# Two-layer transformer trunk with MoBA and MLA attention and gated FFN

A Trainium2 kernel in Tile, and a series of changes to it. Each change is traced through the code, then its result is given.

The kernel streams 370 weight units through three `raw` slots, splits each piece into high and low F32R parts, and consumes one piece per numbered quantum of TensorE matmuls into PSUM banks. Norms, head rotations, softmax steps, transposes and evacuations are attached to quanta with `at(q, f, ...)`, which runs them after quantum q's matmuls, or with `first`, which runs them before. Work attached to one quantum runs in the order in which it was registered. The pools run under `tc.manual_schedule()`, so the order in which the quanta emit instructions is the order of the code, and Tile derives its waits and its slot hand-overs from that order. Attention outputs are kept in `oT`, feed the output projection, and the residual in `xT` then feeds the next norm and the FFN.

## The inputs

The reference program's inputs, by name, type and shape:

~~~text
x: float32 [1, 256, 2048]
attn_norm: float32 [2, 2048]
ffn_norm: float32 [2, 2048]
moba_wq: float32 [1, 2048, 2048]
moba_wk: float32 [1, 2048, 2048]
moba_wv: float32 [1, 2048, 2048]
moba_gq: float32 [1, 128]
moba_gk: float32 [1, 128]
moba_wo: float32 [1, 2048, 2048]
mla_wq_a: float32 [1, 2048, 512]
mla_g_qa: float32 [1, 512]
mla_wq_b: float32 [1, 512, 3072]
mla_wkv_a: float32 [1, 2048, 576]
mla_g_kva: float32 [1, 512]
mla_wkv_b: float32 [1, 512, 4096]
mla_g_qn: float32 [1, 128]
mla_g_kn: float32 [1, 128]
mla_g_qr: float32 [1, 64]
mla_g_kr: float32 [1, 64]
mla_wo: float32 [1, 2048, 2048]
swa_wq: float32 [0, 2048, 2048]
swa_wk: float32 [0, 2048, 256]
swa_wv: float32 [0, 2048, 256]
swa_gq: float32 [0, 64]
swa_gk: float32 [0, 64]
swa_sinks: float32 [0, 32]
swa_wo: float32 [0, 2048, 2048]
diff_wq: float32 [0, 2048, 2048]
diff_wk: float32 [0, 2048, 2048]
diff_wv: float32 [0, 2048, 2048]
diff_gq: float32 [0, 128]
diff_gk: float32 [0, 128]
diff_lq1: float32 [0, 128]
diff_lk1: float32 [0, 128]
diff_lq2: float32 [0, 128]
diff_lk2: float32 [0, 128]
diff_g_sub: float32 [0, 256]
diff_wo: float32 [0, 2048, 2048]
ffn_w_gate: float32 [2, 2048, 5632]
ffn_w_up: float32 [2, 2048, 5632]
ffn_conv_w: float32 [2, 3, 5632]
ffn_conv_b: float32 [2, 5632]
ffn_w_down: float32 [2, 5632, 2048]
~~~

## The kernel

This version passes the check below. Parts that the changes do not touch are left out, as marked.

~~~python
import math
from contextlib import ExitStack
import numpy as np
import concourse.bass as bass
import concourse.tile as tile
from concourse import mybir
from concourse._compat import with_exitstack
F32 = mybir.dt.float32
F32R = mybir.dt.float32r
BF16 = mybir.dt.bfloat16
AF = mybir.ActivationFunctionType
ALU = mybir.AluOpType
PSUM = bass.MemoryType.PSUM
P = 128
S = 256
D = 2048
NT = S // P
KD = D // P
H = 16
DFF = 5632
NF = DFF // P
EPS = 1e-6
NEG = -1e30
MOBA_SCALE = 128 ** -0.5
MLA_SCALE = 192 ** -0.5
KVN = 288
C_AN, C_FN, C_GQA, C_GKVA, C_GQN, C_GKN, C_CW = 0, 32, 64, 68, 72, 73, 74
C_CB = C_CW + 6 * NF
C_END = C_CB + 2 * NF
T_MC, T_MS, T_LC, T_LS = 0, 64, 128, 256
T_END = 384
G_Q, G_K, G_QR, G_KR = 0, 128, 256, 320
G_END = 384
AHEAD_UNITS = 3
PAIRS = 3
AHEAD_PIECES = 4
WO_OPEN = 8
def halves(o):
    return o.rearrange("p (t s) -> p t s", t=2)
def woven(o):
    return o.rearrange("p t s -> p s t")
def unwoven(o):
    return o.rearrange("p (s t) -> p t s", t=2)
MLA_WEIGHTS = {"k": "mla_wkn", "q": "mla_wqn", "v": "mla_wv", "r": "mla_wqr"}
MLA_ORDER = [
# ... lines 46 to 48 left out
class Stream:
    def __init__(self, nc, raw_pool, part_pool, units, by_two):
        self.by_two = by_two
        self.nc, self.raw_pool, self.part_pool = nc, raw_pool, part_pool
        self.units = units
        self.pieces = [(u, i, n) for u, (_, k, n) in enumerate(units) for i in range(k)]
        self.raw, self.parts = {}, {}
        self.loaded = self.split_to = 0
    def load(self, upto):
        while self.loaded < min(upto, len(self.units)):
            u = self.loaded
            src, k, n = self.units[u]
            t = self.raw_pool.tile([P, 4 * 512], F32, name="raw")
            self.nc.sync.dma_start(t[:, : k * n], src)
            self.raw[u] = t
            self.loaded += 1
    def begin(self, load_x):
        ends = (2, 2, 3, 4, 6, 6, 8, 8, 10, 10, 13, 16)
        load_x(0, 1)
        at = 1
        for u in range(AHEAD_UNITS):
            src, k, n = self.units[u]
            self.raw[u] = t = self.raw_pool.tile([P, 4 * 512], F32, name="raw")
            for i in range(k):
                queue = self.nc.scalar if u == i == 0 else self.nc.sync
                queue.dma_start(t[:, i * n : (i + 1) * n], src[:, i * n : (i + 1) * n])
                end = ends[u * k + i]
                if end > at:
                    load_x(at, end)
                    at = end
        self.loaded = AHEAD_UNITS
    def split(self, upto):
        while self.split_to < min(upto, len(self.pieces)):
            i = self.split_to
            u, j, n = self.pieces[i]
            self.load(u + AHEAD_UNITS)
            k = 2 if i % 2 == 0 and self.by_two(i) else 1
            if i % 2 == 0:
                self.pair = [
                    self.part_pool.tile([P, 2 * 512], F32R, name=name) for name in ("whi", "wlo")
                ]
            w = self.raw[u][:, j * n : (j + k) * n]
            hi, lo = (t[:, i % 2 * 512 : (i % 2 + k) * 512] for t in self.pair)
            if n < 512:
                w = w.rearrange("p (c s) -> p c s", s=n // 2)
# ... lines 94 to 102 left out
            self.split_to += k
    def take(self, i):
        return self.parts.pop(i)
@with_exitstack
def trunk(ctx: ExitStack, tc: tile.TileContext, a, out):
    nc = tc.nc
    const = ctx.enter_context(tc.tile_pool(name="const", bufs=1))
    keep = ctx.enter_context(tc.tile_pool(name="keep", bufs=1))
    raw_pool = ctx.enter_context(tc.tile_pool(name="raw", bufs=AHEAD_UNITS))
    part_pool = ctx.enter_context(tc.tile_pool(name="parts", bufs=PAIRS))
    small = ctx.enter_context(tc.tile_pool(name="small", bufs=4))
    ps_acc = ctx.enter_context(tc.tile_pool(name="ps_acc", bufs=4, space=PSUM))
    ps_tp = ctx.enter_context(tc.tile_pool(name="ps_tp", bufs=2, space=PSUM))
    ps_sc = ctx.enter_context(tc.tile_pool(name="ps_sc", bufs=2, space=PSUM))
    ctx.enter_context(tc.manual_schedule())
    mm = nc.tensor.matmul
    def units_of(name, n=512):
        w = a[name]
        return [(w[u], w.shape[2] // n, n) for u in range(w.shape[0])]
    def grouped(name, per, g):
        return units_of(name)[g * per : (g + 1) * per]
# ... lines 124 to 131 left out
    units += units_of("mla_wq_a")
    for kind, g in MLA_ORDER:
        units += grouped(MLA_WEIGHTS[kind], 1, g)
    units += units_of("mla_wo")
    units += units_of("ffn_gu1")
    units += units_of("ffn_down1")
    assert len(units) == 370
    def by_two(i):
        return 24 <= i < 4 * 48 or 4 * 196 <= i < 4 * 222
    ws = Stream(nc, raw_pool, part_pool, units, by_two)
    att = ExitStack()
    att_pool = att.enter_context(tc.tile_pool(name="att", bufs=2))
    xT = keep.tile([P, KD, S], F32, name="xT")
    par = const.tile([P, C_END], F32, name="par")
    ones = const.tile([P, 1], F32, name="ones")
    nc.gpsimd.memset(ones, 1.0)
    zeros = const.tile([P, 512], BF16, name="zeros")
    nc.vector.memset(zeros, 0.0)
    idle = ps_sc.tile([P, 512], F32, name="sc")
    for _ in range(10):
        mm(idle, zeros[:, :P], zeros, start=True, stop=True)
    warm = const.tile([P, 1], F32, name="warm")
    nc.scalar.activation(warm, ones, AF.Square)
    nc.sync.dma_start(par[:, :C_CW], a["par"][:, :C_CW])
    ws.begin(lambda j0, j1: nc.sync.dma_start(xT[:, j0:j1, :], a["xT"][:, j0:j1, :]))
    tab = const.tile([P, T_END], F32, name="tab")
    gains = const.tile([P, G_END], F32, name="gains")
    head_gain = const.tile([P, 2], F32, name="head_gain")
    turned_tab = const.tile([P, 2, 2 * NT, 32], F32, name="turned_tab")
    def load_constants():
        nc.sync.dma_start(par[:, C_CW:], a["par"][:, C_CW:])
        nc.sync.dma_start(tab, a["tab"])
        for off, name in (
            (G_Q, "moba_gq"), (G_K, "moba_gk"), (G_QR, "mla_g_qr"), (G_KR, "mla_g_kr"),
        ):
            src = a[name]
            n = src.shape[1]
            nc.sync.dma_start(
                gains[:, off : off + n],
                bass.AP(tensor=src.tensor, offset=src.offset, ap=[[0, P], [1, n]]),
            )
        for i, name in enumerate(("moba_gq", "moba_gk")):
            src = a[name]
            nc.sync.dma_start(
                head_gain[:, i : i + 1],
                bass.AP(tensor=src.tensor, offset=src.offset, ap=[[1, P], [1, 1]]),
            )
    def gained(dst, c, sn, rot, off):
        g = gains[:, off : off + rot]
        hf = rot // 2
        def over(s):
            return s[:, None, :].to_broadcast([P, NT, s.shape[1]])
        tc_ = tab[:, c : c + NT * rot].rearrange("p (t r) -> p t r", t=NT)
        ts_ = tab[:, sn : sn + NT * rot].rearrange("p (t r) -> p t r", t=NT)
        nc.vector.tensor_tensor(dst[:, :NT], tc_, over(g), op=ALU.mult)
        nc.vector.tensor_tensor(dst[:, NT:, :hf], ts_[:, :, :hf], over(g[:, hf:]), op=ALU.mult)
        nc.vector.tensor_tensor(dst[:, NT:, hf:], ts_[:, :, hf:], over(g[:, :hf]), op=ALU.mult)
    def moba_gains():
        nc.gpsimd.memset(head_gain[:32, :], 1.0)
        for i, off in enumerate((G_Q, G_K)):
            gained(turned_tab[:, i], T_MC, T_MS, 32, off)
    ident = const.tile([P, P], F32, name="ident")
    nc.gpsimd.memset(ident, 0.0)
# ... lines 195 to 198 left out
    mhalf = const.tile([P, 16], F32, name="mhalf")
    nc.gpsimd.memset(mhalf, -0.5)
    mask = const.tile([P, 3 * P], F32, name="mask")
# ... lines 202 to 209 left out
    def at(q, f, *args):
        side.setdefault(q, []).append((f, args))
    def first(q, f, *args):
        ahead.setdefault(q, []).append((f, args))
    def add(f, *args):
        quanta.append((f, args))
        return len(quanta) - 1
    def tok_major(state, lhs, kt, k_last, t_hi, t_lo, n):
        if kt == 0:
            state["acc"] = [ps_acc.tile([P, 512], F32, name="acc") for _ in range(NT)]
        src = lhs()
        def product(t, part):
            w = halves(t_lo if part == 1 else t_hi)[:, :, : n // 2]
            mm(
                state["acc"][t][:, :n], src[:, kt, t, int(part == 2)], woven(w),
                start=kt == 0 and part == 0, stop=kt == k_last and part == 2,
            )
# ... lines 227 to 232 left out
    def open_bank(state):
        state["acc"] = ps_acc.tile([P, 512], F32, name="acc")
# ... lines 235 to 262 left out
    class Norm:
        def __init__(self, gain_col, spread):
            self.gain_col, self.spread = gain_col, spread
            self.h, self.sq, self.kept = None, {}, None
        def high(self, j):
            if self.h is None:
                t = keep.tile([P, KD * 2 * S], F32R, name="h")
                self.h = t.rearrange("p (k t a s) -> p k t a s", k=KD, t=NT, a=2)
            g = par[:, self.gain_col + j : self.gain_col + j + 1]
            nc.scalar.activation(self.h[:, j, :, 0], halves(xT[:, j, :]), AF.Copy, scale=g)
        def low(self, j):
            g = par[:, self.gain_col + j : self.gain_col + j + 1]
            hi, lo = self.h[:, j, :, 0], self.h[:, j, :, 1]
            nc.vector.scalar_tensor_tensor(
                lo, halves(xT[:, j, :]), g, hi.bitcast(F32), op0=ALU.mult, op1=ALU.subtract
            )
        def scaled(self, j):
            self.high(j)
            self.low(j)
        def square(self, j):
            if j == 0:
                self.acc = small.tile([P, S], F32, name="nacc", bufs=1)
                nc.scalar.activation(self.acc, xT[:, j, :], AF.Square)
            else:
                self.sq[j] = small.tile([P, S], F32, name="nsq", bufs=3)
                nc.scalar.activation(self.sq[j], xT[:, j, :], AF.Square)
        def total(self, j):
            if j:
                nc.vector.tensor_tensor(self.acc, self.acc, self.sq.pop(j), op=ALU.add)
        def squares4(self, i):
            t = att_pool.tile([P, 4, S], F32, name=f"sq4{min(i, 1)}", bufs=1)
            nc.scalar.activation(t, xT[:, 4 * i : 4 * i + 4, :], AF.Square)
            if i == 0:
                self.acc4 = t
            self.sq4 = t
        def total4(self, i):
# ... lines 299 to 301 left out
            self.acc = small.tile([P, S], F32, name="nacc", bufs=1)
# ... lines 303 to 305 left out
            )
        def plan(self, q, j):
            at(q, self.high, j)
            at(q, self.square, j)
            at(q + 1, self.low, j)
            at(q + 1, self.total, j)
        def now(self, j):
            self.high(j)
            self.square(j)
            self.low(j)
            self.total(j)
        def sums(self):
            self.rstd = column_rstd(self.acc, 1.0 / D, self.kept)
        def rows(self):
            self.rstd_b = spread_rows(self.rstd) if self.spread else None
    def column_rstd(acc, inv_n, kept=None):
        st = ps_tp.tile([P, 512], F32, name="tp")
        for t in range(NT):
            mm(st[:, t : t + 1], acc[:, t * P : (t + 1) * P], ones, start=True, stop=True)
        ms = small.tile([P, NT], F32, name="ms")
        nc.vector.tensor_scalar(ms, st[:, :NT], inv_n, EPS, op0=ALU.mult, op1=ALU.add)
        r = small.tile([P, NT], F32, name="rstd")
        nc.gpsimd.tensor_tensor(r, ms, mhalf[:, :NT], op=ALU.pow)
        if kept is not None:
            for f, o in kept:
                nc.vector.tensor_scalar(o, ms, EPS / (f * f), None, op0=ALU.mult)
        return r
    def spread_rows(r):
        pb = ps_tp.tile([P, 512], F32, name="tp")
        for t in range(NT):
            nc.tensor.transpose(
                pb[:, t * P : (t + 1) * P], r[:, t : t + 1].to_broadcast([P, P]), ident
            )
        rb = small.tile([P, S], F32, name="rstd_b", bufs=1)
        nc.scalar.copy(rb, pb[:, :S])
        return rb
    def residual(state, j, half):
        x = halves(xT[:, j, :])
        for i in range(2) if half is None else (half,):
            acc = unwoven(state["acc"][:, i * S : (i + 1) * S])
            nc.vector.tensor_tensor(x, x, acc, op=ALU.add)
    def store(j):
        nc.sync.dma_start(out[:, j, :], xT[:, j, :])
    class Heads:
        def __init__(self, state, n_heads, dh, tabs, scale, gain, factor=1.0, eps=None):
            self.eps = eps
            self.state, self.n, self.dh = state, n_heads, dh
            self.tabs, self.scale, self.gain, self.factor = tabs, scale, gain, factor
        def evac(self):
            n, dh = self.n, self.dh
            if dh == P:
                self.x = att_pool.tile([P, NT, n, dh], F32, name="qk", bufs=2)
            else:
                x = env["room"][:, 28:32].rearrange("p k s -> p (k s)")
                self.x = x.rearrange("p (t n d) -> p t n d", t=NT, n=n)
            for t in range(NT):
                dst = halves(self.x[:, t].rearrange("p n d -> p (n d)"))
                src = unwoven(self.state["acc"][t][:, : n * dh])
                if self.scale is None:
                    nc.scalar.copy(dst, src)
                else:
                    nc.scalar.activation(dst, src, AF.Copy, scale=self.scale()[:, t : t + 1])
        def squares(self):
            self.sq = att_pool.tile([P, NT * self.n, self.dh], F32, name="sq", tag="ro1", bufs=1)
            nc.scalar.activation(self.sq, self.x.rearrange("p t n d -> p (t n) d"), AF.Square)
        def squared(self):
            n = NT * self.n
            self.ms = small.tile([P, 16], F32, name="hms")[:, :n]
            nc.vector.tensor_reduce(
                out=self.ms, in_=self.sq, op=ALU.add, axis=mybir.AxisListType.X
            )
        def sums(self):
            n = NT * self.n
            f = self.factor
            if self.eps is None:
                nc.vector.tensor_scalar(
                    self.ms, self.ms, 1.0 / (self.dh * f * f), EPS / (f * f),
                    op0=ALU.mult, op1=ALU.add,
                )
# ... lines 385 to 391 left out
            self.r = small.tile([P, 16], F32, name="hr" if self.dh == P else "rr")[:, :n]
            nc.gpsimd.tensor_tensor(self.r, self.ms, mhalf[:, :n], op=ALU.pow)
        def inverse(self):
            n = NT * self.n
            self.inv = small.tile([P, 16], F32, name="hinv", bufs=2)[:, :n]
            nc.vector.reciprocal(self.inv, self.r)
        def over(self, other, i0):
            r = self.r.rearrange("p (t n) -> p t n", t=NT)
            o = other.inv.rearrange("p (t n) -> p t n", t=NT)[:, :, i0 : i0 + self.n]
            nc.vector.tensor_tensor(r, r, o, op=ALU.mult)
        def scaled(self):
            n = NT * self.n
            x = self.x.rearrange("p t n d -> p (t n) d")
            nc.vector.tensor_tensor(
                x, x, self.r[:, :, None].to_broadcast([P, n, self.dh]), op=ALU.mult
            )
        def rotate(self, stage):
# ... lines 409 to 413 left out
            def over(s):
                return s[:, :, None, :].to_broadcast([P, NT, n, s.shape[2]])
            ct, st = tab_[:, :NT], tab_[:, NT:]
            if stage == 0:
                self.rot_parts = [
                    att_pool.tile([P, NT, n, rot], F32, name=name, bufs=1) for name in ("ro1", "ro2")
# ... lines 420 to 431 left out
        def turned(self, pair, i0):
            tp = ps_tp.tile([P, 512], F32, name="tp")
            flat = self.x.rearrange("p t n d -> p t (n d)")
            for i in range(2):
                for t in range(NT):
                    c = (i0 + i) * P
                    nc.tensor.transpose(
                        tp[:, (i * NT + t) * P : (i * NT + t + 1) * P], flat[:, t, c : c + P], ident
                    )
            pair["tp"] = tp
        def turned_out(self, dst, tp, i0):
            o = dst[:, i0 : i0 + 2, :].rearrange("p a s -> p (a s)")
            nc.scalar.activation(o, tp, AF.Copy, scale=self.gain())
    def three(o, w_hi, w_lo, m_hi, m_lo, start, stop):
        mm(o, w_hi, m_hi, start=start, stop=False)
        mm(o, w_hi, m_lo, start=False, stop=False)
        mm(o, w_lo, m_hi, start=False, stop=stop)
    class Head:
        def __init__(self, h, qT, kT, v, i, oT, scale, rope=None, parts=False):
            self.h, self.qT, self.kT, self.v, self.i = h, qT, kT, v, i
            self.oT, self.scale, self.rope, self.parts = oT, scale, rope, parts
        def factor(self):
            heads, i = self.scale
            return heads().r.rearrange("p (t n) -> p t n", t=NT)[:, :, i]
        def scores(self):
            sc = ps_sc.tile([P, 512], F32, name="sc")
            qT, kT, i = self.qT(), self.kT(), self.i
            if self.parts:
                (q0, q1), (k0, k) = qT, kT
                mm(sc[:, :P], q0[:, i], k0[:, i], start=True, stop=True)
                three(sc[:, P : 3 * P], q1[:, 0, i], q1[:, 1, i], k[:, 0, i], k[:, 1, i], True, True)
            else:
                qr0, qr1, kr0, kr = self.rope()
                mm(sc[:, :P], qT[:, i, :P], kT[:, i, :P], start=True, stop=False)
                mm(sc[:, :P], qr0, kr0, start=False, stop=True)
                mm(sc[:, P : 3 * P], qT[:, i, P:], kT[:, i], start=True, stop=False)
                three(sc[:, P : 3 * P], qr1[:, 0], qr1[:, 1], kr[:, 0], kr[:, 1], False, True)
            self.sc = sc
        def biased(self):
            self.s = att_pool.tile([P, 3 * P], F32, name="s", bufs=3)
            self.st = small.tile([P, 8], F32, name="sst")
            for c, n, k in ((0, P, 0), (P, S, 1)):
                nc.vector.tensor_tensor_reduce(
                    out=self.s[:, c : c + n], in0=self.sc[:, c : c + n], in1=mask[:, c : c + n],
                    scale=1.0, scalar=-3e38, op0=ALU.add, op1=ALU.max,
                    accum_out=self.st[:, k : k + 1],
# ... lines 478 to 480 left out
            )
        def exps(self):
            for c, n, k in ((0, P, 0), (P, S, 1)):
                nc.scalar.activation(
                    self.s[:, c : c + n], self.s[:, c : c + n], AF.Exp,
                    bias=self.st[:, 2 + k : 3 + k], scale=self.factor()[:, k : k + 1],
                    accum_out=self.st[:, 4 + k : 5 + k],
                )
        def normal(self):
            nc.vector.reciprocal(self.st[:, 6:8], self.st[:, 4:6])
            for c, n, k in ((0, P, 0), (P, S, 1)):
                nc.vector.tensor_scalar(
                    self.s[:, c : c + n], self.s[:, c : c + n], self.st[:, 6 + k : 7 + k], None,
                    op0=ALU.mult,
                )
        def turn(self):
            tp = ps_tp.tile([P, 512], F32, name="tp")
            for c in range(3):
                nc.tensor.transpose(tp[:, c * P : (c + 1) * P], self.s[:, c * P : (c + 1) * P], ident)
            self.tp = tp
        def turned(self):
            if not self.parts:
                self.pT = att_pool.tile([P, 3 * P], F32, name="pT", bufs=2)
                nc.scalar.copy(self.pT, self.tp[:, : 3 * P])
                return
            self.pT = att_pool.tile([P, 2, S], F32R, name="pT", bufs=2)
            self.pT1 = att_pool.tile([P, P], F32, name="pT1", bufs=2)
# ... lines 508 to 511 left out
        def values(self):
            o = ps_sc.tile([P, 512], F32, name="sc")
            v = self.v()
            vs = slice(self.i * P, (self.i + 1) * P)
            if self.parts:
                v0, v1 = v
                three(o[:, :S], v0[:, 0, vs], v0[:, 1, vs], self.pT[:, 0], self.pT[:, 1], True, False)
                mm(o[:, P:S], v1[:, vs], self.pT1, start=False, stop=True)
            else:
                mm(o[:, :S], v[:, 0, vs], self.pT[:, :S], start=True, stop=False)
                mm(o[:, P:S], v[:, 1, vs], self.pT[:, S:], start=False, stop=True)
            self.o = o
        def parted(self):
            oT = self.oT()
            hi, lo = oT[:, self.h, :, 0], oT[:, self.h, :, 1]
            o = halves(self.o[:, :S])
            nc.scalar.copy(hi, o)
            nc.vector.tensor_tensor(lo, o, hi.bitcast(F32), op=ALU.subtract)
        def plan(self, q, q_values):
            at(q, self.scores)
            at(q + 1, self.biased)
            at(q + 2, self.exps)
            at(q + 3, self.normal)
            at(q + 6, self.turn)
            at(q + 7, self.turned)
            at(q_values, self.values)
            at(q_values + 1, self.parted)
    n1 = Norm(C_AN, False)
    env = {}
    def moba_tiles(g):
        if g == 0:
            env["oT"] = att_pool.tile([P, H, NT, 2, P], F32R, name="oT", bufs=1)
        env["qT", g] = (
            att_pool.tile([P, 4, P], F32, name="q0", bufs=1),
            att_pool.tile([P, 2, 4, P], F32R, name="q1", bufs=1),
        )
        env["kT", g] = (
            att_pool.tile([P, 4, P], F32, name="k0", bufs=1),
            att_pool.tile([P, 2, 4, S], F32R, name="k", bufs=1),
        )
        env["v", g] = (
            att_pool.tile([P, 2, 512], F32R, name="v"), att_pool.tile([P, 512], F32, name="v1"),
        )
    def whole(o, src, gain):
        if gain is None:
            nc.scalar.copy(o, src)
        else:
            nc.scalar.activation(o, src, AF.Copy, scale=gain)
    def low_part(hi, lo, src, gain):
        if gain is None:
            nc.vector.tensor_tensor(lo, src, hi.bitcast(F32), op=ALU.subtract)
        else:
            nc.vector.scalar_tensor_tensor(
                lo, src, gain, hi.bitcast(F32), op0=ALU.mult, op1=ALU.subtract
            )
    def in_parts(hi, lo, src, gain):
        whole(hi, src, gain)
        low_part(hi, lo, src, gain)
    def queries_out(dst, tp, i0, gain):
        q0, q1 = dst
        src = tp.rearrange("p (a t s) -> p a t s", a=2, t=NT)
        hi, lo = q1[:, 0, i0 : i0 + 2], q1[:, 1, i0 : i0 + 2]
        whole(hi, src[:, :, 1], gain)
        whole(q0[:, i0 : i0 + 2], src[:, :, 0], gain)
        low_part(hi, lo, src[:, :, 1], gain)
    def keys_out(dst, tp, i0, gain):
        k0, k = dst
        src = tp.rearrange("p (a s) -> p a s", a=2)
        hi, lo = k[:, 0, i0 : i0 + 2], k[:, 1, i0 : i0 + 2]
        whole(hi, src, gain)
        whole(k0[:, i0 : i0 + 2], src[:, :, :P], gain)
        low_part(hi, lo, src, gain)
    def evac_parts(state, key, scale):
        v0, v1 = env[key]
# ... lines 586 to 593 left out
    def evac_values(state, key, scale):
        for t in range(NT):
            dst, src = halves(env[key][:, t, :]), unwoven(state["acc"][t][:, :512])
            if scale is None:
                nc.scalar.copy(dst, src)
            else:
                nc.scalar.activation(dst, src, AF.Copy, scale=scale()[:, t : t + 1])
    def plan_turns(q, hs, out):
        for i0 in (0, 2):
            pair = {}
            at(q + i0 // 2, hs.turned, pair, i0)
            at(q + i0 // 2 + 1, lambda p=pair, i0=i0: out(p["tp"], i0))
    at(-1, n1.scaled, 0)
    eps_qk = const.tile([P, 2, NT], F32, name="eps_qk")
    n1.kept = [(MOBA_SCALE, eps_qk[:, 0]), (1.0, eps_qk[:, 1])]
    at(9, load_constants)
    at(17, moba_gains)
    for g in range(4):
        for kind in "qkv":
            state = {"first": g == 0 and kind == "q"}
            for kt in range(KD):
                q = add(tok_major, state, lambda: n1.h, kt, KD - 1)
                if g == 0 and kind == "q" and kt + 1 < KD:
                    first(q + 1, n1.scaled, kt + 1)
            if g == 0 and kind == "q":
                for i in range(4):
                    at(q + 5 + 3 * i, n1.squares4, i)
                for i in range(1, 5):
                    at(q + 7 + 3 * i, n1.total4, i)
                at(q + 21, n1.sums)
            if kind == "q":
                at(q, moba_tiles, g)
            if kind == "v":
                at(q, evac_parts, state, ("v", g), lambda: n1.rstd)
                q_v = q
                continue
            w = "qk".index(kind)
            hs = Heads(
                state, 4, P, lambda w=w: turned_tab[:, w], None,
                lambda w=w: head_gain[:, w : w + 1], 1.0 if w else MOBA_SCALE, eps_qk[:, w],
            )
            env[kind, g] = hs
            at(q, hs.evac)
            at(q + 1, hs.squares)
            if w:
                d = 0 if g else 6
                at(q + 2, hs.squared)
                at(q + d + 2, hs.sums)
                at(q + d + 5, hs.scaled)
                at(q + d + 5, hs.rotate, 0)
                at(q + d + 6, hs.rotate, 1)
                plan_turns(q + d + 9, hs, lambda tp, i0, g=g, hs=hs: keys_out(env["kT", g], tp, i0, hs.gain()))
                q_k = q + d + 11
            else:
                at(q + 2, hs.squared)
                at(q + (23 if g == 0 else 3), hs.sums)
                at(q + 4, hs.rotate, 0)
                at(q + 5, hs.rotate, 1)
                plan_turns(q + 8, hs, lambda tp, i0, g=g, hs=hs: queries_out(env["qT", g], tp, i0, hs.gain()))
        for i in range(4):
            hd = Head(
                4 * g + i, lambda g=g: env["qT", g], lambda g=g: env["kT", g], lambda g=g: env["v", g],
                i, lambda: env["oT"], (lambda g=g: env["q", g], i), parts=True,
            )
            q0 = q_k + 1 + (2 * i if g == 3 else 3 * i)
            hd.plan(q0, max(q0 + 9, q_v + 2 + i))
    def plan_wo(norm, order):
        states = {}
        seen = set()
        done = {}
        ready = []
        last = None
        for j, kq in order:
            wide = j >= WO_OPEN
            pr = j if wide else j // 2 - KD
            states.setdefault(pr, {})
            fresh = pr not in seen
            seen.add(pr)
            def work(t_hi, t_lo, n, j=j, kq=kq, pr=pr, fresh=fresh):
                if fresh:
                    open_bank(states[pr])
                feat_major(states[pr], lambda: env["oT"], 4 * kq, KD - 1, fresh, t_hi, t_lo, n, j % 2)
            def work_wide(t_hi, t_lo, n, kq=kq, pr=pr, fresh=fresh):
                feat_wide(states[pr], lambda: env["oT"], 4 * kq, KD - 1, fresh, t_hi, t_lo, n)
            last = add(work_wide if wide else work)
            done[j] = done.get(j, 0) + 1
            if wide:
                if done[j] == 4:
                    at(last, residual, states[pr], j, None)
                    ready.append((last, j))
            elif done[j] == 4 and done.get(j ^ 1, 0) == 4:
                for jj in (j & ~1, j | 1):
                    at(last, residual, states[pr], jj, jj % 2)
                    ready.append((last, jj))
        nxt = 0.0
        for i, (q, jj) in enumerate(ready):
            nxt = max(nxt, q + 1)
            if i < KD - 1:
                norm.plan(int(nxt), jj)
                nxt += 2.5
            else:
                at(int(nxt) - 1, norm.now, jj)
        at(last + 3, norm.sums)
        at(last + 4, norm.rows)
        return last
# ... lines 699 to 701 left out
    def open_ffn(layer):
# ... lines 703 to 707 left out
        ffn["pool"] = ffn["stack"].enter_context(tc.tile_pool(name=f"ffn{layer}", bufs=2))
        ffn["a"] = ffn["pool"].tile([P, NF, NT, 2, P], F32R, name="a", bufs=1)
        ffn["g"] = [ffn["pool"].tile([P, S + 2], F32, name=f"g{i}", bufs=1) for i in range(2)]
        for g in ffn["g"]:
            nc.vector.memset(g[:, 0:2], 0.0)
    class FTile:
        def __init__(self, layer, j, norm):
            self.layer, self.j, self.norm = layer, j, norm
            self.gate, self.up = {}, {}
        def cw(self, i):
            c = C_CW + (self.layer * 3 + i) * NF + self.j
            return par[:, c : c + 1]
        def rest(self, state):
            state["lo"] = ffn["pool"].tile([P, S], F32, name="lo")
            nc.scalar.copy(state["lo"], state["acc"][:, S:])
        def total(self, state):
            nc.vector.tensor_tensor(state["lo"], state["lo"], state["acc"][:, :S], op=ALU.add)
            return unwoven(state["lo"])
        def evac_gate(self):
            self.g = ffn["g"][self.j % 2]
            nc.vector.tensor_tensor(
                halves(self.g[:, 2:]), self.total(self.gate), halves(self.norm.rstd_b), op=ALU.mult
            )
        def conv_last(self):
            self.c = ffn["pool"].tile([P, S], F32, name="c")
            cb = C_CB + self.layer * NF + self.j
            nc.scalar.activation(
                self.c, self.g[:, 2:], AF.Identity, bias=par[:, cb : cb + 1], scale=self.cw(2)
            )
        def conv_rest(self):
            for i in (1, 0):
                nc.vector.scalar_tensor_tensor(
                    self.c, self.g[:, i : i + S], self.cw(i), self.c, op0=ALU.mult, op1=ALU.add
                )
        def silu(self):
            nc.scalar.activation(self.c, self.c, AF.Silu)
        def scaled(self):
            nc.vector.tensor_tensor(self.c, self.c, self.norm.rstd_b, op=ALU.mult)
        def product(self):
            c = halves(self.c)
            nc.vector.tensor_tensor(c, c, self.total(self.up), op=ALU.mult)
        def high(self):
            nc.scalar.copy(ffn["a"][:, self.j, :, 0], halves(self.c))
        def low(self):
            hi, lo = ffn["a"][:, self.j, :, 0], ffn["a"][:, self.j, :, 1]
            nc.vector.tensor_tensor(lo, halves(self.c), hi.bitcast(F32), op=ALU.subtract)
    def plan_gate_up(layer, norm):
        for j in range(NF):
            f = FTile(layer, j, norm)
            for kind, st in (("g", f.gate), ("u", f.up)):
                for kq in range(4):
                    q = add(lambda t_hi, t_lo, n, st=st, kq=kq: feat_wide(
                        st, lambda: norm.h, 4 * kq, KD - 1, kq == 0, t_hi, t_lo, n))
                if kind == "g":
                    if j == 0:
                        at(q, open_ffn, layer)
                    at(q, f.rest, st)
                    at(q + 1, f.evac_gate)
                    at(q + 2, f.conv_last)
                    at(q + 3, f.conv_rest)
                    at(q + 4, f.silu)
                    at(q + 4, f.scaled)
                else:
                    at(q, f.rest, st)
                    at(q + 1, f.product)
                    at(q + 2, f.high)
                    at(q + 3, f.low)
# ... lines 775 to 794 left out
    def open_mla():
        nonlocal att_pool
        ffn["stack"].close()
        att_pool = att2.enter_context(tc.tile_pool(name="att2", bufs=2))
        env["ckv"] = att_pool.tile([P, NT, 2 * KVN], F32, name="ckv", tag="ro2", bufs=1)
        env["ckvT"] = att_pool.tile([P, 4, NT, 2, P], F32R, name="ckvT", bufs=1)
        env["cqT"] = att_pool.tile([P, 4, NT, 2, P], F32R, name="cqT", bufs=1)
        env["oT"] = att_pool.tile([P, H, NT, 2, P], F32R, name="oT", bufs=1)
        env["qr0"] = att_pool.tile([P, 8, P], F32, name="qr0", bufs=1)
        env["qr1"] = att_pool.tile([P, 2, 8, P], F32R, name="qr1", bufs=1)
        env["kr0"] = att_pool.tile([P, 2, P], F32, name="kr0", bufs=1)
        env["kr"] = att_pool.tile([P, 2, 2, S], F32R, name="kr", bufs=1)
    def kva_evac(state, half):
        for t in range(NT):
            nc.scalar.activation(
                halves(env["ckv"][:, t, half * KVN : (half + 1) * KVN]),
                unwoven(state["acc"][t][:, :KVN]),
                AF.Copy, scale=n3.rstd[:, t : t + 1],
            )
    def kva_stats():
        ss = small.tile([P, NT, 2], F32, name="kvss")
        for t in range(NT):
            for k, (lo, hi) in enumerate(((0, 512), (512, 576))):
                junk = att_pool.tile([P, 512], F32, name="kvjunk", tag="ro1", bufs=1)
# ... lines 819 to 823 left out
        ms = small.tile([P, NT * 2], F32, name="kvms")
        nc.vector.tensor_scalar(ms, ss.rearrange("p t k -> p (t k)"), EPS, None, op0=ALU.add)
        env["kvr"] = small.tile([P, NT * 2], F32, name="kvr")
# ... lines 827 to 836 left out
    def kva_rotate():
        env["krr"] = att_pool.tile([P, NT, 2, 64], F32, name="krr", bufs=1)
        for t in range(NT):
# ... lines 840 to 842 left out
            t1 = att_pool.tile([P, 64], F32, name="kro1", bufs=2)
            t2 = att_pool.tile([P, 64], F32, name="kro2", bufs=2)
# ... lines 845 to 849 left out
    def kva_turn(r):
        tp = ps_tp.tile([P, 512], F32, name="tp")
        for t in range(NT):
            nc.tensor.transpose(
                tp[:, t * P : (t + 1) * P], env["ckv"][:, t, r * P : (r + 1) * P], ident
            )
        env["ckv_tp", r] = tp
    def kva_turned(r):
        hi, lo = env["ckvT"][:, r, :, 0], env["ckvT"][:, r, :, 1]
        g = par[:, C_GKVA + r : C_GKVA + r + 1]
        in_parts(hi, lo, halves(env["ckv_tp", r][:, :S]), g)
    def kr_turn():
        tp = env["kr_tp"] = ps_tp.tile([P, 512], F32, name="tp")
        for t in range(NT):
            nc.tensor.transpose(
                tp[:, t * P : (t + 1) * P], env["krr"][:, t].rearrange("p i d -> p (i d)"), ident
            )
# ... lines 867 to 875 left out
    def cq_part(state, r):
# ... lines 877 to 881 left out
        if r == 0:
            cq["acc"] = att_pool.tile([P, S], F32, name="cacc", bufs=1)
            nc.scalar.activation(halves(cq["acc"]), src, AF.Square)
        else:
            sq = small.tile([P, S], F32, name="nsq", bufs=3)
            nc.scalar.activation(halves(sq), src, AF.Square)
            nc.vector.tensor_tensor(cq["acc"], cq["acc"], sq, op=ALU.add)
    def cq_sums():
        st = ps_tp.tile([P, 512], F32, name="tp")
        for t in range(NT):
            mm(st[:, t : t + 1], cq["acc"][:, t * P : (t + 1) * P], ones, start=True, stop=True)
        ms = small.tile([P, NT], F32, name="cms")
# ... lines 894 to 898 left out
        f = small.tile([P, NT], F32, name="cf")
        nc.gpsimd.tensor_tensor(f, ms, mhalf[:, :NT], op=ALU.pow)
        cq["scale"] = small.tile([P, NT], F32, name="cscale", bufs=1)
        nc.vector.tensor_tensor(cq["scale"], f, r, op=ALU.mult)
    def gained_tables():
        env["gtab"] = att_pool.tile([P, 2 * NT, 64], F32, name="gtab", bufs=1)
# ... lines 905 to 927 left out
    for r in range(4):
        state = {}
        for kq in range(4):
            q = add(lambda t_hi, t_lo, n, st=state, kq=kq: feat_major(
                st, lambda: n3.h, 4 * kq, KD - 1, kq == 0, t_hi, t_lo, n))
        at(q, cq_part, state, r)
    at(q + 4, cq_sums)
    def open_room():
        t = keep.tile([P, KD * 2 * S], F32, name="room", tag="h")
        env["room"] = t[:, : 32 * S].rearrange("p (k s) -> p k s", k=32)
    at(q, open_room)
    def mla_tiles(g):
        i = 4 * (g % 2)
        env["qT", g] = env["room"][:, i : 4 + i]
        env["kT", g] = env["room"][:, 8 + i : 12 + i]
        i = 4 * (g % 3)
        env["v", g] = env["room"][:, 16 + i : 20 + i].rearrange("p (t c) s -> p t (c s)", t=NT)
    def column(c):
        return lambda: par[:, c : c + 1]
    for kind, g in MLA_ORDER:
        state = {}
        for kt in range(4):
            q = add(tok_major, state, lambda kind=kind: env["ckvT" if kind in "kv" else "cqT"], kt, 3)
        if kind == "k":
            at(q, mla_tiles, g)
        if kind == "v":
            at(q, evac_values, state, ("v", g), None)
            continue
        if kind == "r":
            hs = Heads(state, 8, 64, lambda: env["gtab"], lambda: cq["scale"], None, MLA_SCALE)
            env["r", g] = hs
            at(q, hs.evac)
            at(q + 1, hs.squares)
            at(q + 2, hs.squared)
            at(q + 3, hs.rotate, 0)
            at(q + 4, hs.rotate, 1)
            at(q + 2, hs.sums)
            at(q + 6, hs.inverse)
            plan_turns(q + 9, hs, lambda tp, i0, u=g: queries_out(
                (env["qr0"], env["qr1"]), tp, 4 * u + i0, None))
            continue
        hs = Heads(state, 4, P, None, None if kind == "k" else lambda: cq["scale"],
                   column(C_GKN if kind == "k" else C_GQN), 1.0 if kind == "k" else MLA_SCALE)
        at(q, hs.evac)
        at(q + 1, hs.squares)
        at(q + 2, hs.squared)
        at(q + 2, hs.sums)
        if kind == "q":
            at(q + 5, lambda hs=hs, g=g: hs.over(env["r", g // 2], g % 2 * 4))
        at(q + 5, hs.scaled)
        plan_turns(q + 8, hs, lambda tp, i0, g=g, hs=hs, kind=kind: hs.turned_out(env[kind + "T", g], tp, i0))
        if kind == "q":
            for i in range(4):
                h = 4 * g + i
                hd = Head(
                    h, lambda g=g: env["qT", g], lambda g=g: env["kT", g], lambda g=g: env["v", g],
                    i, lambda: env["oT"], (lambda g=g: env["r", g // 2], h % 8),
                    rope=lambda h=h: (
                        env["qr0"][:, h // 2], env["qr1"][:, :, h // 2],
                        env["kr0"][:, h % 2], env["kr"][:, h % 2],
                    ),
                )
                q0 = q + 11 + (2 if g == 3 else 3) * i
                hd.plan(q0, q0 + 9)
    n4 = Norm(C_FN + KD, True)
    plan_wo(n4, WO_ORDER2)
    plan_gate_up(1, n4)
    plan_down_feat(None)
    assert len(quanta) == len(ws.pieces), (len(quanta), len(ws.pieces))
    ws.split(1)
    for f, args in side.pop(-1):
        f(*args)
    for q, (f, args) in enumerate(quanta):
        for g, gargs in ahead.pop(q, []):
            g(*gargs)
        ws.split(q + min(1 + q // 6, AHEAD_PIECES) + (1 + q) % 2 * by_two(q))
        f(*args, *ws.take(q))
        for g, gargs in side.pop(q, []):
            g(*gargs)
# ... lines 1007 to 1010 left out
def wo_order(opened):
    order = []
    for lo, hi in ((0, opened), *((j, j + 2) for j in range(opened, KD, 2))):
        if hi - lo > 2:
            for kqs in ((0, 1), (2,), (3,)):
                order += [(j, kq) for j in range(lo, hi) for kq in kqs]
        else:
            order += [(j, kq) for j in range(lo, hi) for kq in range(4)]
    return order
WO_ORDER = WO_ORDER2 = wo_order(WO_OPEN)
def _units(pieces, per=4):
    n = pieces.shape[0]
    return np.ascontiguousarray(
        pieces.reshape(n // per, per, P, -1).transpose(0, 2, 1, 3).reshape(n // per, P, -1)
    )
def _by_token(w, n=512):
    k, m = w.shape
    return _units(w.reshape(k // P, P, m // n, n).transpose(2, 0, 1, 3).reshape(-1, P, n))
def _feature_pieces(w):
    k, m = w.shape
    return w.reshape(k // 512, 4, P, m // P, P).transpose(3, 0, 2, 1, 4).reshape(m // P, k // 512, P, 512)
def _by_feature(w, order=None):
    p = _feature_pieces(w)
    if order is not None:
        p = np.stack([p[j, kq] for j, kq in order])
    return _units(p.reshape(-1, P, 512))
def _columns(v):
    return v.reshape(-1, P).T
# ... lines 1039 to 1077 left out
def kernel(**inputs):
# ... lines 1079 to 1082 left out
    for name, v in _layout(inputs).items():
        v = np.ascontiguousarray(v)
        arrays[f"in_{name}"] = v
        aps[name] = nc.dram_tensor(
            f"in_{name}", v.shape, mybir.dt.from_np(v.dtype), kind="ExternalInput"
        ).ap()
    out = nc.dram_tensor("out_0", (P, KD, S), F32, kind="ExternalOutput").ap()
# ... lines 1090 to 1094 left out
~~~

## The check

Each version is built for the chip and then run in the instruction-level simulator with its race detector on. The run must end, and the outputs must be finite and agree with the reference within bounds. A version can fail by a data race (a PSUM bank conflict among them), a semaphore race, a deadlock, NaN or inf, wrong values, a read of memory that it has not written, or a refusal by the build. The simulator fills memory that was never written with NaN and refuses most reads of bytes that still belong to an earlier tile. Tile gives a tile its slot at its first write; tiles of one tag take their slots in the order in which the code first writes them, while other ready work may be reordered; a deadlock over slots is found when the kernel is built.

## Change 1, to the kernel above

~~~diff
--- before.py
+++ after.py
@@ -620,7 +620,7 @@
                     at(q + 5 + 3 * i, n1.squares4, i)
                 for i in range(1, 5):
                     at(q + 7 + 3 * i, n1.total4, i)
-                at(q + 21, n1.sums)
+                at(q + 25, n1.sums)
             if kind == "q":
                 at(q, moba_tiles, g)
             if kind == "v":
@@ -636,7 +636,7 @@
             at(q, hs.evac)
             at(q + 1, hs.squares)
             if w:
-                d = 0 if g else 6
+                d = 0 if g else 9
                 at(q + 2, hs.squared)
                 at(q + d + 2, hs.sums)
                 at(q + d + 5, hs.scaled)
~~~

The change queues `n1.sums` four quanta later and, in the first MoBA group, moves the key heads' `sums`, `scaled`, `rotate` and turns three quanta later. Two things are to be checked: whether the first group's query `hs.sums` is queued after `n1.sums` has written `eps_qk`, and whether `keys_out` fills `env["kT", 0]` before the first `Head.scores` reads it.

After the sixteen quanta of the first `q` loop, `q` is 15. `at(q + 25, n1.sums)` therefore lands at quantum 40. The query heads still use `at(q + (23 if g == 0 else 3), hs.sums)`, which is quantum 38. These heads were built with `eps_qk[:, w]` as `eps`, so they do not take the `if self.eps is None:` branch. The only writer of `eps_qk` is the loop `for f, o in kept:` in `column_rstd`, reached through `n1.sums`. The query's read is thus emitted at 38 and the write at 40. Tile orders accesses as the code emits them, so the write is placed behind the read, and the query's factor is computed from bytes of `eps_qk` that nothing has written.

The key loop ends at `q` = 31 and `d` is 9. The turns run at 49 and 50, and `keys_out` runs at 50 and 51. `q_k` is 51, so the first `scores` is at 52, after both pairs of key heads. The key `hs.sums`, at 42, also follows quantum 40. The query's read of `eps_qk` alone breaks the kernel, and on a chip it would take stale bytes too.

Verdict: it reads memory that it has not written, or goes out of bounds.

Result: the version read memory that it had not written, or went out of bounds.

~~~text
RuntimeError: Attempt to read data for sbuf tensor eps_qk_147 (id: 21) accessed memory that's uninitialized
~~~

## Change 2, to the kernel above

~~~diff
--- before.py
+++ after.py
@@ -636,7 +636,7 @@
             at(q, hs.evac)
             at(q + 1, hs.squares)
             if w:
-                d = 0 if g else 6
+                d = 0 if g else 9
                 at(q + 2, hs.squared)
                 at(q + d + 2, hs.sums)
                 at(q + d + 5, hs.scaled)
@@ -646,10 +646,11 @@
                 q_k = q + d + 11
             else:
                 at(q + 2, hs.squared)
-                at(q + (23 if g == 0 else 3), hs.sums)
-                at(q + 4, hs.rotate, 0)
-                at(q + 5, hs.rotate, 1)
-                plan_turns(q + 8, hs, lambda tp, i0, g=g, hs=hs: queries_out(env["qT", g], tp, i0, hs.gain()))
+                at(q + (27 if g == 0 else 3), hs.sums)
+                d = 0 if g else 2
+                at(q + d + 4, hs.rotate, 0)
+                at(q + d + 5, hs.rotate, 1)
+                plan_turns(q + d + 8, hs, lambda tp, i0, g=g, hs=hs: queries_out(env["qT", g], tp, i0, hs.gain()))
         for i in range(4):
             hd = Head(
                 4 * g + i, lambda g=g: env["qT", g], lambda g=g: env["kT", g], lambda g=g: env["v", g],
~~~

The change delays, in the first MoBA group only, the key heads' `sums`-to-turns chain by three quanta, the query `hs.sums` by four, and the query rotates and turns by two. Two things are to be checked: whether both first-group `hs.sums` calls follow the `n1.sums` that writes `eps_qk`, and whether the shifted rotates and turns finish with their `ro1` and `qk` slots before later heads need them.

The first query loop ends at `q` = 15 and the first key loop at `q` = 31. `n1.sums` stays at 15 + 21 = 36, where `column_rstd` writes both halves of `eps_qk` through `kept`. The query `hs.sums` moves to 15 + 27 = 42 and the key `hs.sums` to 31 + 9 + 2 = 42. Both reads follow the write. The results are in time as well: key `scaled` runs at 45, and the first `exps`, which reads the query's `r`, runs at 54.

Query `squares` and `squared` use `ro1` at 16 and 17, and the rotates use `ro1` and `ro2` at 21 and 22, after `moba_gains` at 17. Key `squares` takes `ro1` at 32 and is reduced at 33; the key rotates follow at 45 and 46. The next group's `squares` comes at 64.

Of the two `qk` slots, the query's is filled at 15 and last transposed at 26, and the key's at 31 and 50. The next `evac` calls are at 63 and 79. `queries_out` ends at 27 and `keys_out` at 51, before the first `scores` at 52. The group's last `scores` is at 61, before the next group's first `queries_out` at 72 refills the single `q0` and `q1` slots, so these slots and operands are ready.

Verdict: it passes the check.

Result: the version passed the check.

## Change 3, to the kernel above

~~~diff
--- before.py
+++ after.py
@@ -34,6 +34,7 @@
 AHEAD_UNITS = 3
 PAIRS = 3
 AHEAD_PIECES = 4
+BY_PIECE = 5
 WO_OPEN = 8
 def halves(o):
     return o.rearrange("p (t s) -> p t s", t=2)
@@ -59,7 +60,9 @@
             u = self.loaded
             src, k, n = self.units[u]
             t = self.raw_pool.tile([P, 4 * 512], F32, name="raw")
-            self.nc.sync.dma_start(t[:, : k * n], src)
+            step = n if u < BY_PIECE else k * n
+            for c in range(0, k * n, step):
+                self.nc.sync.dma_start(t[:, c : c + step], src[:, c : c + step])
             self.raw[u] = t
             self.loaded += 1
     def begin(self, load_x):
@@ -158,24 +161,27 @@
     gains = const.tile([P, G_END], F32, name="gains")
     head_gain = const.tile([P, 2], F32, name="head_gain")
     turned_tab = const.tile([P, 2, 2 * NT, 32], F32, name="turned_tab")
-    def load_constants():
-        nc.sync.dma_start(par[:, C_CW:], a["par"][:, C_CW:])
-        nc.sync.dma_start(tab, a["tab"])
-        for off, name in (
-            (G_Q, "moba_gq"), (G_K, "moba_gk"), (G_QR, "mla_g_qr"), (G_KR, "mla_g_kr"),
-        ):
-            src = a[name]
-            n = src.shape[1]
-            nc.sync.dma_start(
-                gains[:, off : off + n],
-                bass.AP(tensor=src.tensor, offset=src.offset, ap=[[0, P], [1, n]]),
-            )
-        for i, name in enumerate(("moba_gq", "moba_gk")):
+    def load_gain(name, off):
+        src = a[name]
+        n = src.shape[1]
+        nc.sync.dma_start(
+            gains[:, off : off + n],
+            bass.AP(tensor=src.tensor, offset=src.offset, ap=[[0, P], [1, n]]),
+        )
+    def load_moba():
+        nc.sync.dma_start(tab[:, :T_LC], a["tab"][:, :T_LC])
+        for i, (name, off) in enumerate((("moba_gq", G_Q), ("moba_gk", G_K))):
+            load_gain(name, off)
             src = a[name]
             nc.sync.dma_start(
                 head_gain[:, i : i + 1],
                 bass.AP(tensor=src.tensor, offset=src.offset, ap=[[1, P], [1, 1]]),
             )
+    def load_rest():
+        nc.sync.dma_start(par[:, C_CW:], a["par"][:, C_CW:])
+        nc.sync.dma_start(tab[:, T_LC:], a["tab"][:, T_LC:])
+        load_gain("mla_g_qr", G_QR)
+        load_gain("mla_g_kr", G_KR)
     def gained(dst, c, sn, rot, off):
         g = gains[:, off : off + rot]
         hf = rot // 2
@@ -606,8 +612,9 @@
     at(-1, n1.scaled, 0)
     eps_qk = const.tile([P, 2, NT], F32, name="eps_qk")
     n1.kept = [(MOBA_SCALE, eps_qk[:, 0]), (1.0, eps_qk[:, 1])]
-    at(9, load_constants)
-    at(17, moba_gains)
+    at(12, load_moba)
+    at(44, load_rest)
+    at(20, moba_gains)
     for g in range(4):
         for kind in "qkv":
             state = {"first": g == 0 and kind == "q"}
@@ -620,7 +627,7 @@
                     at(q + 5 + 3 * i, n1.squares4, i)
                 for i in range(1, 5):
                     at(q + 7 + 3 * i, n1.total4, i)
-                at(q + 21, n1.sums)
+                at(q + 25, n1.sums)
             if kind == "q":
                 at(q, moba_tiles, g)
             if kind == "v":
@@ -636,7 +643,7 @@
             at(q, hs.evac)
             at(q + 1, hs.squares)
             if w:
-                d = 0 if g else 6
+                d = 0 if g else 9
                 at(q + 2, hs.squared)
                 at(q + d + 2, hs.sums)
                 at(q + d + 5, hs.scaled)
~~~

The change loads early weights by piece, splits the constant loads into `load_moba` and `load_rest`, and delays `moba_gains`, `n1.sums` and the first group's key chain. Two things are to be checked: whether `moba_gains` has written `turned_tab` before the first group's query `hs.rotate` reads it, and whether `n1.sums` has written `eps_qk` before the first group's query `hs.sums` reads it.

`at(20, moba_gains)` puts the two `gained` calls, the only writers of `turned_tab`, at quantum 20. The first `q` loop ends at `q` = 15, and the query's `at(q + 4, hs.rotate, 0)` is left as it was, at quantum 19. Those heads get `lambda w=w: turned_tab[:, w]` as their table, and `rotate` cuts it with `ct, st = tab_[:, :NT], tab_[:, NT:]` ahead of `if stage == 0:`. Stage 0 is therefore emitted one quantum before the table is written. Tile can only make the later write wait for this earlier read, so the read finds bytes of `turned_tab` that nothing has filled. Stage 1, at 20, follows the write, because `moba_gains` was registered there first.

`n1.sums` moves to 15 + 25 = 40, while the query `hs.sums` stays at 15 + 23 = 38. That read of `eps_qk` also precedes its write in `column_rstd`, which is a second fault. It stands nineteen quanta later in the code than the rotate, so the read of `turned_tab` is met first. A chip would rotate the queries with stale bytes as well.

Verdict: it reads memory that it has not written, or goes out of bounds.

Result: the version read memory that it had not written, or went out of bounds.

~~~text
RuntimeError: Attempt to read data for sbuf tensor turned_tab_131 (id: 17) accessed memory that's uninitialized
~~~

## Change 4, on top of change 2

~~~diff
--- before.py
+++ after.py
@@ -527,6 +527,19 @@
             o = halves(self.o[:, :S])
             nc.scalar.copy(hi, o)
             nc.vector.tensor_tensor(lo, o, hi.bitcast(F32), op=ALU.subtract)
+        def plan_by(self, q, tp, sc):
+            q = sc.take(q)
+            at(q, self.scores)
+            at(q + 1, self.biased)
+            at(q + 2, self.exps)
+            at(q + 3, self.normal)
+            q_turn = tp.take(q + 6)
+            at(q_turn, self.turn)
+            at(q_turn + 1, self.turned)
+            q_values = sc.take(q_turn + 3)
+            at(q_values, self.values)
+            at(q_values + 1, self.parted)
+            return q
         def plan(self, q, q_values):
             at(q, self.scores)
             at(q + 1, self.biased)
@@ -620,7 +633,7 @@
                     at(q + 5 + 3 * i, n1.squares4, i)
                 for i in range(1, 5):
                     at(q + 7 + 3 * i, n1.total4, i)
-                at(q + 21, n1.sums)
+                at(q + 25, n1.sums)
             if kind == "q":
                 at(q, moba_tiles, g)
             if kind == "v":
~~~

The change adds a `plan_by` method to `Head`, with no caller in the diff, and queues `n1.sums` four quanta later. Two things are to be checked: whether the first group's query and key `hs.sums` are both queued after `n1.sums` has written `eps_qk`, and whether `n1.rstd` is set before the first `evac_parts` uses it as its scale.

The first `q` loop ends at `q` = 15, so `at(q + 25, n1.sums)` is quantum 40. Its input `self.acc` is complete by then, since the last `total4` is at 15 + 7 + 12 = 34. `column_rstd` writes both halves of `eps_qk` in `for f, o in kept:`. In the version it starts from, the query `hs.sums` is at 15 + 27 = 42 and the key `hs.sums`, with `q` = 31 and `d` = 9, at 31 + 9 + 2 = 42. Both reads are emitted two quanta after the write, so Tile makes them wait for it.

`self.rstd` is assigned when `sums` runs, at 40. The first `v` loop covers quanta 32 to 47, so `evac_parts` runs at 47, and its `lambda: n1.rstd` is evaluated there, seven quanta after the assignment. The query and key heads of this group pass `None` as their scale and do not use `n1.rstd`.

The PSUM tile `tp` that `column_rstd` takes at 40 falls between the query turns, evacuated at 26 and 27, and the key turns at 49 and 50, so two slots suffice. The planning loops still call `hd.plan`; nothing calls `plan_by`.

Verdict: it passes the check.

Result: the version passed the check.
